# Start-up of the first feed-forward stage: earlier first silu and gating product, with the first output-weight split moved from the vector engine to GPSIMD

A Trainium2 kernel in raw Bass, reviewed for correctness before it was run.

## The reference

~~~python
import math
import jax, jax.numpy as jnp
from jax import lax
import numpy as np
D_MODEL = 1024
BATCH = 1
SEQ = 256
DEPTH = 2
N_MIXERS = 2
N_CONV_LAYERS = (DEPTH + 1) // 2
N_ATTN_LAYERS = DEPTH // 2
D_FF = 2816
CONV_WIDTH = 3
HEAD_DIM = 64
N_Q_HEADS = D_MODEL // HEAD_DIM
N_KV_HEADS = 4
GROUP = N_Q_HEADS // N_KV_HEADS
WINDOW = 128
BLOCK = 128
ROPE_THETA = 10000.0
RMS_EPS = 1e-6
kernel_name = "hybrid_shortconv_swa_sink_macaron"
def rmsnorm(x, g):
    x32 = x.astype(jnp.float32)
    y = x32 * lax.rsqrt(jnp.mean(x32 * x32, axis=-1, keepdims=True) + RMS_EPS)
    return y.astype(x.dtype) * g
def swiglu(x, w_in, w_out):
    gate, up = jnp.split(x @ w_in, 2, axis=-1)
    return (jax.nn.silu(gate) * up) @ w_out
def short_conv_mixer(h, w_in, conv_k, w_out):
    S = h.shape[1]
    gate_b, gate_c, u = jnp.split(h @ w_in, 3, axis=-1)
    z = gate_c * u
    zp = jnp.pad(z, ((0, 0), (CONV_WIDTH - 1, 0), (0, 0)))
    conv = conv_k[0] * zp[:, 0:S]
    for tap in range(1, CONV_WIDTH):
        conv = conv + conv_k[tap] * zp[:, tap:tap + S]
    return (gate_b * conv) @ w_out
def rope_tables(positions, dtype):
    inv_freq = ROPE_THETA ** (-jnp.arange(0, HEAD_DIM, 2, dtype=jnp.float32) / HEAD_DIM)
    ang = positions.astype(jnp.float32)[..., None] * inv_freq
    return jnp.cos(ang)[:, :, None, :].astype(dtype), jnp.sin(ang)[:, :, None, :].astype(dtype)
def apply_rope(t, cos, sin):
    t1, t2 = jnp.split(t, 2, axis=-1)
    return jnp.concatenate([t1 * cos - t2 * sin, t2 * cos + t1 * sin], axis=-1)
def banded_keys(t, nb):
    B = t.shape[0]
    tb = t.reshape(B, nb, BLOCK, N_KV_HEADS, HEAD_DIM)
    prev = jnp.concatenate([jnp.zeros_like(tb[:, :1]), tb[:, :-1]], axis=1)
    return jnp.concatenate([prev, tb], axis=2)
def sliding_window_attention(h, positions, w_qkv, sinks, w_o):
    B, S, _ = h.shape
    nb = S // BLOCK
    qkv = h @ w_qkv
    q, k, v = jnp.split(qkv, [N_Q_HEADS * HEAD_DIM, (N_Q_HEADS + N_KV_HEADS) * HEAD_DIM], axis=-1)
    q = q.reshape(B, S, N_Q_HEADS, HEAD_DIM)
    k = k.reshape(B, S, N_KV_HEADS, HEAD_DIM)
    v = v.reshape(B, S, N_KV_HEADS, HEAD_DIM)
    cos, sin = rope_tables(positions, h.dtype)
    q = apply_rope(q, cos, sin)
    k = apply_rope(k, cos, sin)
    qb = q.reshape(B, nb, BLOCK, N_KV_HEADS, GROUP, HEAD_DIM)
    kw = banded_keys(k, nb)
    vw = banded_keys(v, nb)
    scale = 1.0 / math.sqrt(HEAD_DIM)
    s = jnp.einsum('bnqkgd,bnskd->bnkgqs', qb, kw).astype(jnp.float32) * scale
    qi = jnp.arange(BLOCK)[:, None]
    kj = jnp.arange(2 * BLOCK)[None, :]
    dist = qi + BLOCK - kj
    in_band = (dist >= 0) & (dist < WINDOW)
    blk = jnp.arange(nb)[:, None, None]
    mask = in_band[None] & ((blk > 0) | (kj >= BLOCK)[None])
    s = jnp.where(mask[None, :, None, None], s, jnp.finfo(jnp.float32).min)
    sink = jnp.broadcast_to(sinks.astype(jnp.float32).reshape(1, 1, N_KV_HEADS, GROUP, 1, 1),
                            s.shape[:-1] + (1,))
    p = jax.nn.softmax(jnp.concatenate([s, sink], axis=-1), axis=-1)[..., :-1].astype(h.dtype)
    o = jnp.einsum('bnkgqs,bnskd->bnqkgd', p, vw).reshape(B, S, N_Q_HEADS * HEAD_DIM)
    return o @ w_o
def setup_inputs(seed: int = 0) -> dict:
    key = jax.random.key(seed)
    ks = jax.random.split(key, 20)
    D, F = D_MODEL, D_FF
    qkv_w = (N_Q_HEADS + 2 * N_KV_HEADS) * HEAD_DIM
    def nrm(k, shape, fan_in):
        return jax.random.normal(k, shape, jnp.float32) * (fan_in ** -0.5)
    def gain(k, shape):
        return 1.0 + 0.05 * jax.random.normal(k, shape, jnp.float32)
    x = jax.random.normal(ks[0], (BATCH, SEQ, D), jnp.float32)
    positions = jnp.broadcast_to(jnp.arange(SEQ, dtype=jnp.int32)[None, :], (BATCH, SEQ))
    return {
        "x": x,
        "positions": positions,
        "ln_ff1": gain(ks[1], (DEPTH, D)),
        "w_ff1_in": nrm(ks[2], (DEPTH, D, 2 * F), D),
        "w_ff1_out": nrm(ks[3], (DEPTH, F, D), F),
        "ln_mix": gain(ks[4], (DEPTH, D)),
        "ln_ff2": gain(ks[5], (DEPTH, D)),
        "w_ff2_in": nrm(ks[6], (DEPTH, D, 2 * F), D),
        "w_ff2_out": nrm(ks[7], (DEPTH, F, D), F),
        "conv_w_in": nrm(ks[8], (N_CONV_LAYERS, D, 3 * D), D),
        "conv_kernel": nrm(ks[9], (N_CONV_LAYERS, CONV_WIDTH, D), CONV_WIDTH),
        "conv_w_out": nrm(ks[10], (N_CONV_LAYERS, D, D), D),
        "attn_w_qkv": nrm(ks[11], (N_ATTN_LAYERS, D, qkv_w), D),
        "attn_sinks": 0.5 * jax.random.normal(ks[12], (N_ATTN_LAYERS, N_Q_HEADS), jnp.float32),
        "attn_w_o": nrm(ks[13], (N_ATTN_LAYERS, N_Q_HEADS * HEAD_DIM, D), N_Q_HEADS * HEAD_DIM),
        "ln_final": gain(ks[14], (D,)),
    }
def reference(x, positions, ln_ff1, w_ff1_in, w_ff1_out, ln_mix, ln_ff2, w_ff2_in, w_ff2_out,
              conv_w_in, conv_kernel, conv_w_out, attn_w_qkv, attn_sinks, attn_w_o, ln_final):
    for i in range(DEPTH):
        x = x + 0.5 * swiglu(rmsnorm(x, ln_ff1[i]), w_ff1_in[i], w_ff1_out[i])
        h = rmsnorm(x, ln_mix[i])
        j = i // N_MIXERS
        if i % N_MIXERS == 0:
            x = x + short_conv_mixer(h, conv_w_in[j], conv_kernel[j], conv_w_out[j])
        else:
            x = x + sliding_window_attention(h, positions, attn_w_qkv[j], attn_sinks[j], attn_w_o[j])
        x = x + 0.5 * swiglu(rmsnorm(x, ln_ff2[i]), w_ff2_in[i], w_ff2_out[i])
    return rmsnorm(x, ln_final)
_drawn_inputs = setup_inputs
def setup_inputs(seed=0):
    import zlib
    import numpy as np
    out = dict(_drawn_inputs(seed))
    spreads = {}
    factors = {'attn_sinks': 8.0}
    for name, (base, spread) in spreads.items():
        noise = np.random.default_rng([zlib.crc32(name.encode()), seed]).standard_normal(out[name].shape)
        drawn = base * np.exp(spread * noise) if base else spread * noise
        out[name] = __import__('jax').numpy.asarray(drawn.astype(out[name].dtype))
    for name, factor in factors.items():
        out[name] = (out[name] * factor).astype(out[name].dtype)
    return out
~~~

## The kernel before

This version passed the check below.

Parts that the change does not touch are left out, as marked.

~~~python
from contextlib import ExitStack
import math
import numpy as np
import concourse.bass as bass
from concourse import mybir
F32 = mybir.dt.float32
F32R = mybir.dt.float32r
I32 = mybir.dt.int32
ALU = mybir.AluOpType
ACT = mybir.ActivationFunctionType
AX = mybir.AxisListType
P = 128
D = 1024
SEQ = 256
NT = SEQ // P
KD = D // P
F = 2816
UNIT = 256
NJ = F // UNIT
W = 512
HALF = KD // 2
HD = 64
NKV = 4
NQ = 16
EPS = 1e-6
THETA = 10000.0
NEG = -3.4028234663852886e38
FF, CONV, ATTN = "ff", "conv", "attn"
STAGES = [FF, CONV, FF, FF, ATTN, FF]
IN_UNITS = {FF: NJ, CONV: 3 * D // W, ATTN: (NQ + 2 * NKV) * HD // W}
OUT_UNITS = {FF: NJ, CONV: D // UNIT, ATTN: D // UNIT}
IN_BASE = [sum(IN_UNITS[k] for k in STAGES[:s]) for s in range(len(STAGES) + 1)]
OUT_BASE = [sum(OUT_UNITS[k] for k in STAGES[:s]) for s in range(len(STAGES) + 1)]
FF_INDEX = {0: 0, 2: 1, 3: 2, 5: 3}
WARM_UP = 7
PIECES = 4
LOOP_FROM, LOOP_TURNS = 2, 4
Q = 32
CONV_COLS = [D, 2 * D, D + W, 2 * D + W, 0, W]
ATTN_COLS = [NQ * HD, 0, W]
GAIN_ROWS = len(STAGES) * KD
CONV_ROWS = 3 * KD
# ... lines 43 to 57 left out
GROUPS = 12
BATCH_LAST = [1, 5, 7, 11]
# ... lines 60 to 65 left out
def build(nc, x_in, positions, ln_ff1, w_ff1_in, w_ff1_out, ln_mix, ln_ff2, w_ff2_in, w_ff2_out,
# ... lines 67 to 71 left out
    with ExitStack() as ctx:
        def sb(name, shape, dt=F32):
            return ctx.enter_context(nc.sbuf_tensor(name, shape, dt))
        def sem(name):
            return ctx.enter_context(nc.semaphore(name))
        raw_in = sb("raw_in", [P, KD, W])
        raw_out = sb("raw_out", [P, 2, D])
        in_hi = sb("in_hi", [P, 2, KD, W], F32R)
        in_lo = sb("in_lo", [P, 2, KD, W], F32R)
        out_hi = sb("out_hi", [P, 2, 2, D], F32R)
        out_lo = sb("out_lo", [P, 2, 2, D], F32R)
        x = sb("x", [P, NT, D])
        xT_hi = sb("xT_hi", [P, KD, SEQ], F32R)
# ... lines 85 to 106 left out
        mean_sq = sb("mean_sq", [P, 2 * 7])
        rstd = sb("rstd", [P, 2 * 7])
        fin_sq = sb("fin_sq", [P, 3])
        minus_half = sb("minus_half", [P, 1])
# ... lines 111 to 124 left out
        PAD = SEQ + 2
# ... lines 126 to 142 left out
        acc = [[ctx.enter_context(nc.psum_tensor(f"acc{t}{h}", [P, W], F32)) for h in range(2)] for t in range(NT)]
        proj = [ctx.enter_context(nc.psum_tensor(f"proj{t}", [P, W], F32)) for t in range(NT)]
        tp = [ctx.enter_context(nc.psum_tensor(f"tp{i}", [P, W], F32)) for i in range(2)]
# ... lines 146 to 165 left out
        in_lo_done = sem("in_lo_done")
        out_hi_done = sem("out_hi_done")
        out_lo_done = sem("out_lo_done")
        proj_done = sem("proj_done")
        out_used = sem("out_used")
# ... lines 171 to 182 left out
        h_ready = sem("h_ready")
        hT_ps = sem("hT_ps")
        hT_moved = sem("hT_moved")
        hT_hi_done = sem("hT_hi_done")
# ... lines 187 to 236 left out
        def _(sp):
            def load_in(u, s, col, up=None, pieces=range(PIECES), to=raw_in, free=True, landed=in_landed):
                src = w_in[s].rearrange("(k p) n -> p k n", p=P)
                for q in pieces:
                    if free:
                        sp.wait_ge(in_lo_done, PIECES * (u - 1) + q + 1)
                    ks = slice(2 * q, 2 * q + 2)
                    if up is None:
                        sp.dma_start(raw_in[:, ks, :], src[:, ks, bass.ds(col, W)]).then_inc(in_landed[q], 32)
                    else:
# ... lines 247 to 249 left out
            def load_out(o, s, row):
                for h in range(2):
                    if not isinstance(o, int) or o >= 1:
                        sp.wait_ge(out_lo_done, 2 * (o - 1) + h + 1)
                    sp.dma_start(raw_out[:, h, :], w_out[s][bass.ds(row + h * P, P), :]).then_inc(out_landed[h], 16)
            def first_in(s):
                if s == len(STAGES):
                    return
                col = {FF: 0, CONV: CONV_COLS[0], ATTN: ATTN_COLS[0]}[STAGES[s]]
                load_in(IN_BASE[s], s, col, F if STAGES[s] == FF else None)
            sp.dma_start(x[:, 0, :], x_in[0, 0:P, :]).then_inc(x_landed[0], 16)
            load_in(0, 0, 0, F, (0, 1), free=False, landed=first_landed)
# ... lines 262 to 294 left out
                    load_out(o + 1, s, UNIT)
                    first_in(s + 1)
                    load_out(o + 2, s, 2 * UNIT)
                    load_out(o + 3, s, 3 * UNIT)
                    sp.wait_ge(out_used, OUT_BASE[s + 1])
                    sp.dma_start(g_fin, ln_final.partition_broadcast(P)).then_inc(g_fin_landed, 16)
            sp.wait_ge(fin_first, 1)
            sp.dma_start(out[0, 0:P, :], fin[:, 0, :]).then_inc(stored, 16)
            sp.wait_ge(fin_right, 1)
            sp.dma_start(out[0, P:2 * P, W:D], fin[:, 1, W:D]).then_inc(stored, 16)
            sp.wait_ge(stored, 16 * (NT + 1))
        @block.gpsimd
        def _(pool):
            pool.memset(ident[:, :], 0.0).then_inc(ident_ready, 1)
            pool.wait_ge(ident_ready, 1)
            pool.affine_select(out=ident[:, :], in_=ident[:, :], compare_op=ALU.not_equal, fill=1.0, base=0,
                               pattern=[[-1, P]], channel_multiplier=1).then_inc(ident_ready, 1)
            pool.memset(minus_half[:, :], -0.5).then_inc(consts_ready, 1)
            pool.memset(band[:, :], 0.0).then_inc(consts_ready, 1)
            pool.wait_ge(consts_ready, 2)
            pool.affine_select(out=band[:, :], in_=band[:, :], compare_op=ALU.is_ge, fill=NEG, base=-1,
                               pattern=[[1, 2 * P]], channel_multiplier=-1).then_inc(consts_ready, 1)
            pool.wait_ge(consts_ready, 3)
            pool.affine_select(out=band[:, :], in_=band[:, :], compare_op=ALU.is_ge, fill=NEG, base=P,
                               pattern=[[-1, 2 * P]], channel_multiplier=1).then_inc(consts_ready, 1)
            def rope_sums(n):
                heads = NKV if n < 2 else 8
                a = rope_cos[:, 0:heads * HD].rearrange("p (h e d) -> p h e d", h=heads, e=2)
                b = rope_sin[:, 0:heads * HD].rearrange("p (h e d) -> p h e d", h=heads, e=2)
                pool.wait_ge(rope_ab, n + 1)
                if n >= 4:
                    pool.wait_ge(qk_ps, n - 1)
                tok = k_tok[:, n, :] if n < 2 else q_tok[:, n % 2, :]
                to = tok.rearrange("p (h e d) -> p h e d", h=heads, e=2)
                pool.tensor_tensor(to[:, :, 0, :], a[:, :, 0, :], b[:, :, 1, :], ALU.subtract).then_inc(rope_out, 1)
                pool.tensor_tensor(to[:, :, 1, :], a[:, :, 1, :], b[:, :, 0, :], ALU.add).then_inc(rope_out, 1)
            for m in range(len(STAGES) + 1):
                for t in range(NT if m < len(STAGES) else 1):
                    i = 2 * m + t
                    pool.wait_ge(sq_ready, i + 1)
                    pool.tensor_scalar(mean_sq[:, i:i + 1], sq_sum[:, i:i + 1], 1.0 / D, EPS,
                                       ALU.mult, ALU.add).then_inc(mean_ready, 1)
                    pool.wait_ge(mean_ready, i + 1)
                    pool.tensor_tensor(rstd[:, i:i + 1], mean_sq[:, i:i + 1], minus_half[:, :],
                                       ALU.pow).then_inc(rstd_ready, 1)
                if m < len(STAGES) and STAGES[m] == CONV:
                    pool.memset(z_feat[:, :, 0:2], 0.0).then_inc(pads_ready, 1)
                if m < len(STAGES) and STAGES[m] == ATTN:
                    for n in range(6):
                        rope_sums(n)
            last = 2 * len(STAGES) + 1
            pool.wait_ge(fin_sq_ready, 1)
            pool.tensor_scalar(fin_sq[:, 2:3], fin_sq[:, 0:1], EPS, None, ALU.add).then_inc(fin_eps_ready, 1)
            pool.wait_ge(fin_mean_ready, 1)
            pool.tensor_tensor(rstd[:, last:last + 1], mean_sq[:, last:last + 1], minus_half[:, :],
                               ALU.pow).then_inc(fin_rstd_ready, 1)
        @block.scalar
        def _(act):
            def split_in(u, slot, pieces, raw=raw_in):
                for q in pieces:
                    if isinstance(u, int) and u == 0:
                        act.wait_ge(first_landed[q], 32)
                    else:
                        act.wait_ge(in_landed[q], 32 * u)
                    if q == 0 and (not isinstance(u, int) or u >= 2):
                        act.wait_ge(proj_done, 2 * (u - 1))
                    act.activation(in_hi[:, slot, 2 * q:2 * q + 2, :], raw[:, 2 * q:2 * q + 2, :],
                                   ACT.Copy).then_inc(in_hi_done, 1)
            def split_out(o, slot, halves=(0, 1)):
                for h in halves:
                    act.wait_ge(out_landed[h], 16 * (o + 1))
                    if h == 0 and (not isinstance(o, int) or o >= 2):
                        act.wait_ge(out_used, o - 1)
                    act.activation(out_hi[:, slot, h, :], raw_out[:, h, :], ACT.Copy).then_inc(out_hi_done, 1)
            def split_late_out(s, n, halves=(0, 1)):
                slot = (IN_BASE[s + 1] - 1) % 2
                for h in halves:
# ... lines 372 to 375 left out
                    act.activation(in_hi[:, slot, k:k + 2, :],
                                   raw_out[:, h, :].rearrange("p (k n) -> p k n", k=2), ACT.Copy).then_inc(out_hi_done, 1)
            def norm_hi(m, t):
                for half in range(2):
# ... lines 380 to 383 left out
            def squares(m, t):
# ... lines 385 to 387 left out
                    act.wait_ge(x_ready, 4 * (m - 1) + 2 * t + 2)
                i = 2 * m + t
                if i >= 1:
                    act.wait_ge(sq_ready, i)
                act.activation(gated[:, :], x[:, t, :], ACT.Square, accum_out=sq_sum[:, i:i + 1]).then_inc(sq_ready, 1)
            def silu(c, u, t, first_of=None):
                act.wait_ge(proj_done, 2 * u + t + 1)
                if first_of is not None:
                    act.wait_ge(rstd_ready, 2 * first_of + t + 1)
                    act.wait_ge(sq_ready, 2 * first_of + 2)
                act.activation(silu_buf[:, t, :], proj[t][:, 0:UNIT], ACT.Silu,
                               scale=rstd_col[0][:, t:t + 1]).then_inc(silu_done, 1)
            def hidden_hi(f, j, slot):
                act.wait_ge(hT_moved, (NJ - 1) * f + j + 1)
                act.activation(hT_hi[:, slot, :, :], hT_f[:, :, :], ACT.Copy).then_inc(hT_hi_done, 1)
            def last_hidden_hi(f, slot):
                act.wait_ge(hT_ps, f + 1)
                act.activation(hT_hi[:, slot, :, :].rearrange("p k n -> p (k n)"), tp[0][:, :],
                               ACT.Copy).then_inc(hT_hi_done, 1)
            def first_hi(half):
                act.wait_ge(x0g_ready, half + 1)
                ks = slice(half * HALF, (half + 1) * HALF)
                act.activation(xT_hi[:, ks, 0:P], x0g[:, ks, :], ACT.Copy).then_inc(x0_hi_done, 1)
            for n, g in enumerate(gains):
                act.dma_start(rows[n * 2 * KD:(n + 1) * 2 * KD, :],
                              g.rearrange("l (k p) -> (l k) p", p=P)).then_inc(rows_landed if n else first_rows_landed, 16)
            act.dma_start(rows[GAIN_ROWS:GAIN_ROWS + CONV_ROWS, :],
                          conv_kernel[0].rearrange("w (k p) -> (w k) p", p=P)).then_inc(rows_landed, 16)
            rstd_col = [None]
            act.wait_ge(consts_ready, 1)
            act.activation(warm[:, :], minus_half[:, :], ACT.Silu)
            split_in(0, 0, (0, 1))
            squares(0, 0)
            norm_hi(0, 1)
            split_in(0, 0, (2, 3))
            squares(0, 1)
            for half in range(2):
                first_hi(half)
            for s, kind in enumerate(STAGES):
                u, o, m = IN_BASE[s], OUT_BASE[s], s
                rstd_col[0] = rstd[:, 2 * m:2 * m + 2]
                next_u = IN_BASE[s + 1] if s + 1 < len(STAGES) else None
                if kind == FF:
                    f, c = FF_INDEX[s], NJ * FF_INDEX[s]
                    if s > 0 and STAGES[s - 1] != FF:
                        act.wait_ge(out_used, o)
                    raw = raw_in if s > 0 else raw_next
                    split_in(u + 1, (u + 1) % 2, (0, 1), raw)
                    silu(c, u, 0, m)
                    split_in(u + 1, (u + 1) % 2, (2, 3), raw)
                    silu(c, u, 1, m)
                    split_out(o, o % 2)
                    if s == 3:
                        act.wait_ge(trig_arg, 1)
                        act.activation(sin_t[:, :, :], angle[:, :, :], ACT.Sin).then_inc(trig_ready, 1)
                        act.activation(cos_t[:, :, :], turns[:, :, :], ACT.Sin).then_inc(trig_ready, 1)
                    def middle(j, par):
                        hidden_hi(f, j - 1, (c + par + 1) % 2)
                        silu(c + j, u + j, 0)
                        split_in(u + j + 1, (u + par + 1) % 2, (0, 1, 2))
                        silu(c + j, u + j, 1)
                        split_in(u + j + 1, (u + par + 1) % 2, (3,))
                        split_out(o + j, (o + par) % 2)
                    middle(1, 1)
                    with act.Fori(0, LOOP_TURNS) as i:
                        for b in range(2):
                            middle(LOOP_FROM + 2 * i + b, b)
                    j = NJ - 1
                    hidden_hi(f, j - 1, (c + j - 1) % 2)
                    silu(c + j, u + j, 0)
                    split_out(o + j, (o + j) % 2)
                    if next_u:
                        split_in(next_u, next_u % 2, (0,))
                    silu(c + j, u + j, 1)
                    last_hidden_hi(f, (c + j) % 2)
                    if next_u:
                        split_in(next_u, next_u % 2, (1, 2, 3))
                    if next_u and STAGES[s + 1] == ATTN:
                        split_out(OUT_BASE[s + 1], OUT_BASE[s + 1] % 2)
                elif kind == CONV:
                    def c_rows(n, q, t):
                        act.wait_ge(proj_done, 2 * (u + q) + t + 1)
                        if n == 0:
                            act.wait_ge(rstd_ready, 2 * m + t + 1)
                        if 1 <= n <= 2:
# ... lines 473 to 475 left out
                        act.activation(c_tok[:, t, :], proj[t][:, :], ACT.Copy,
                                       scale=rstd_col[0][:, t:t + 1]).then_inc(c_ready, 1)
                    def y_hi_conv(half, t):
                        act.wait_ge(y_f_ready, 2 * half + t + 1)
# ... lines 480 to 488 left out
                    unit(2, everything)
                    split_out(o, o % 2)
                    unit(3, everything)
                    c_rows(1, 2, 0)
                    c_rows(1, 2, 1)
                    unit(4, everything)
                    split_out(o + 1, (o + 1) % 2)
                    unit(5, everything)
                    c_rows(2, 4, 0)
# ... lines 498 to 508 left out
                else:
                    def v_rows(t):
                        act.wait_ge(proj_done, 2 * u + t + 1)
                        act.wait_ge(rstd_ready, 2 * m + t + 1)
                        act.activation(v_tok[:, t, :], proj[t][:, 256:512], ACT.Copy,
                                       scale=rstd_col[0][:, t:t + 1]).then_inc(v_ready, 1)
                    def qk_hi(n):
                        act.wait_ge(qk_ps, n + 1)
# ... lines 517 to 564 left out
                    probs_out(0)
                    split_out(o + 1, (o + 1) % 2)
                    exps(2)
                    probs_out(1)
# ... lines 569 to 615 left out
            act.wait_ge(xg_ready, 1)
            act.activation(fin[:, 0, :], fin[:, 0, :], ACT.Copy, scale=rstd[:, 2 * last:2 * last + 1]).then_inc(fin_first, 1)
            act.wait_ge(fin_rstd_ready, 1)
            act.wait_ge(xg_ready, 2)
            act.activation(fin[:, 1, 0:W], fin[:, 1, 0:W], ACT.Copy,
                           scale=rstd[:, 2 * last + 1:2 * last + 2]).then_inc(fin_left, 1)
            act.wait_ge(fin_left, 1)
            act.dma_start(out[0, P:2 * P, 0:W], fin[:, 1, 0:W]).then_inc(stored, 16)
        @block.vector
        def _(dve):
# ... lines 626 to 630 left out
            def split_in(u, slot, pieces, raw=raw_in):
                for q in pieces:
                    dve.wait_ge(in_hi_done, PIECES * u + q + 1)
                    dve.tensor_tensor(in_lo[:, slot, 2 * q:2 * q + 2, :], raw[:, 2 * q:2 * q + 2, :],
                                      in_hi[:, slot, 2 * q:2 * q + 2, :].bitcast(F32),
                                      ALU.subtract).then_inc(in_lo_done, 1)
            def split_out(o, slot, halves=(0, 1)):
                for h in halves:
                    dve.wait_ge(out_hi_done, 2 * o + h + 1)
                    dve.tensor_tensor(out_lo[:, slot, h, :], raw_out[:, h, :], out_hi[:, slot, h, :].bitcast(F32),
                                      ALU.subtract).then_inc(out_lo_done, 1)
            def split_late_out(s, n, halves=(0, 1)):
                slot = (IN_BASE[s + 1] - 1) % 2
                for h in halves:
                    dve.wait_ge(out_hi_done, 2 * (OUT_BASE[s] + n) + h + 1)
                    k = late_out_at(n, h)
                    dve.tensor_tensor(in_lo[:, slot, k:k + 2, :],
                                      raw_out[:, h, :].rearrange("p (k n) -> p k n", k=2),
                                      in_hi[:, slot, k:k + 2, :].bitcast(F32),
                                      ALU.subtract).then_inc(out_lo_done, 1)
            def residual(m, t, scale, halves=(0, 1)):
                for half in halves:
# ... lines 653 to 672 left out
            def norm_rest(m, t):
                for half in range(2):
# ... lines 675 to 677 left out
                    dve.tensor_tensor(xT_lo[:, ks, ts], pair[:, half, :].rearrange("p (k n) -> p k n", k=HALF),
                                      xT_hi[:, ks, ts].bitcast(F32), ALU.subtract).then_inc(xT_lo_done, 1)
            def hidden(c, t, after=None):
                dve.wait_ge(silu_done, 2 * c + t + 1)
                if after is not None:
                    dve.wait_ge(*after)
                dve.scalar_tensor_tensor(out=hid_buf[:, t, :], in0=proj[t][:, UNIT:2 * UNIT],
                                         scalar=rstd_col[0][:, t:t + 1], in1=silu_buf[:, t, :],
                                         op0=ALU.mult, op1=ALU.mult).then_inc(h_ready, 1)
            def move_hidden(c):
# ... lines 688 to 694 left out
            def hidden_lo(c, slot):
                dve.wait_ge(hT_hi_done, c + 1)
                dve.tensor_tensor(hT_lo[:, slot, :, :], hT_f[:, :, :],
                                  hT_hi[:, slot, :, :].bitcast(F32), ALU.subtract).then_inc(hT_lo_done, 1)
            def last_hidden_lo(c, slot):
                dve.wait_ge(hT_hi_done, c + 1)
                dve.tensor_tensor(hT_lo[:, slot, :, :].rearrange("p k n -> p (k n)"), tp[0][:, :],
                                  hT_hi[:, slot, :, :].rearrange("p k n -> p (k n)").bitcast(F32),
                                  ALU.subtract).then_inc(hT_lo_done, 1)
            def rope_angles():
                dve.wait_ge(pos_landed, 48)
                step(dve.tensor_copy(pos_f[:, :], pos_i[:, :]))
                for t in range(NT):
                    step(dve.tensor_scalar(angle[:, t, :], freq[:, :], pos_f[:, t:t + 1], None, ALU.mult))
                magic = 1.5 * 2.0 ** 23
                step(dve.tensor_scalar(turns[:, :, :], angle[:, :, :], 1.0 / (2 * math.pi), magic, ALU.mult, ALU.add))
                step(dve.tensor_scalar(turns[:, :, :], turns[:, :, :], -magic, None, ALU.add))
                for part in two_pi_parts(4, 8):
                    step(dve.scalar_tensor_tensor(out=angle[:, :, :], in0=turns[:, :, :], scalar=-part,
                                                  in1=angle[:, :, :], op0=ALU.mult, op1=ALU.add))
                top = 3.1415925
                step(dve.tensor_scalar(angle[:, :, :], angle[:, :, :], top, -top, ALU.min, ALU.max))
                step(dve.scalar_tensor_tensor(out=turns[:, :, :], in0=angle[:, :, :], scalar=-1.0,
                                              in1=angle[:, :, :], op0=ALU.mult, op1=ALU.max))
                dve.tensor_scalar(turns[:, :, :], turns[:, :, :], -1.0, math.pi / 2, ALU.mult, ALU.add).then_inc(trig_arg, 1)
                dve.tensor_scalar(neg_sink[:, :], sink[:, :], -1.0, None, ALU.mult).then_inc(vec_step, 1)
                steps[0] += 1
            rstd_col = [None]
            def first_gain(half):
                dve.wait_ge(xT_ps, half + 1)
                ks = slice(half * HALF, (half + 1) * HALF)
                dve.tensor_tensor(x0g[:, ks, :], tp4[half], gain_of(0, half), ALU.mult).then_inc(x0g_ready, 1)
            def first_lo(half):
                dve.wait_ge(x0_hi_done, half + 1)
                ks = slice(half * HALF, (half + 1) * HALF)
                dve.tensor_tensor(xT_lo[:, ks, 0:P], x0g[:, ks, :], xT_hi[:, ks, 0:P].bitcast(F32),
                                  ALU.subtract).then_inc(x0_lo_done, 1)
            dve.memset(warm_src, 1.0).then_inc(warm_ready, 1)
            dve.wait_ge(cols_ps, 1)
            dve.tensor_copy(cols[:, 0:2 * KD], proj[1][:, 0:2 * KD]).then_inc(cols_ready, 1)
            dve.wait_ge(cols_ready, 1)
            first_gain(0)
            first_gain(1)
            dve.wait_ge(cols_ps, 2)
            dve.tensor_copy(cols[:, 2 * KD:], proj[1][:, 2 * KD:GAIN_ROWS + CONV_ROWS]).then_inc(cols_ready, 1)
            dve.wait_ge(cols_ready, 2)
            split_in(0, 0, (0, 1))
            norm_lo(0, 1)
            split_in(0, 0, (2, 3))
            for half in range(2):
                first_lo(half)
            for s, kind in enumerate(STAGES):
                u, o, m = IN_BASE[s], OUT_BASE[s], s
                rstd_col[0] = rstd[:, 2 * m:2 * m + 2]
                next_u = IN_BASE[s + 1] if s + 1 < len(STAGES) else None
                if kind == FF:
                    f, c = FF_INDEX[s], NJ * FF_INDEX[s]
                    raw = raw_in if s > 0 else raw_next
                    split_in(u + 1, (u + 1) % 2, (0, 1), raw)
                    hidden(c, 0, (hT_ps, f) if f else None)
                    split_in(u + 1, (u + 1) % 2, (2, 3), raw)
                    hidden(c, 1)
                    move_hidden(c)
                    split_out(o, o % 2)
                    def middle(j, par):
                        hidden_lo(c + j - 1, (c + par + 1) % 2)
                        hidden(c + j, 0, (hT_moved, (NJ - 1) * f + j))
                        split_in(u + j + 1, (u + par + 1) % 2, (0, 1, 2))
                        hidden(c + j, 1)
                        split_in(u + j + 1, (u + par + 1) % 2, (3,))
                        split_out(o + j, (o + par) % 2)
                        move_hidden(c + j)
                    middle(1, 1)
                    with dve.Fori(0, LOOP_TURNS) as i:
                        for b in range(2):
                            middle(LOOP_FROM + 2 * i + b, b)
                    if s == 2:
                        rope_angles()
                    j = NJ - 1
                    hidden_lo(c + j - 1, (c + j - 1) % 2)
                    hidden(c + j, 0, (hT_moved, (NJ - 1) * f + j))
                    split_out(o + j, (o + j) % 2)
                    if next_u:
                        split_in(next_u, next_u % 2, (0,))
                    hidden(c + j, 1)
                    last_hidden_lo(c + j, (c + j) % 2)
                    if next_u:
                        split_in(next_u, next_u % 2, (1, 2, 3))
                elif kind == CONV:
                    def z_rows(half, q, t):
                        dve.wait_ge(proj_done, 2 * (u + q) + t + 1)
                        dve.wait_ge(c_ready, 2 * half + t + 1)
                        if half == 1:
                            dve.wait_ge(z_feat_ready, 1)
                        dve.scalar_tensor_tensor(out=z_tok[:, t, :], in0=proj[t][:, :],
                                                 scalar=rstd_col[0][:, t:t + 1], in1=c_tok[:, t, :],
                                                 op0=ALU.mult, op1=ALU.mult).then_inc(z_ready, 1)
                    def z_to_features(half):
                        dve.wait_ge(z_ready, 2 * half + 2)
                        ks = slice(half * HALF, (half + 1) * HALF)
# ... lines 795 to 800 left out
                    def taps(half):
                        dve.wait_ge(z_feat_ready, half + 1)
                        dve.wait_ge(pads_ready, 1)
                        for tap in range(3):
                            for n in range(HALF):
# ... lines 806 to 808 left out
                                if tap == 0:
                                    dve.tensor_scalar(to, src, cols[:, at:at + 1], None,
                                                      ALU.mult).then_inc(conv_step, 1)
                                else:
# ... lines 813 to 823 left out
                    def y_lo_conv(half, t):
                        ks, ts = slice(half * HALF, (half + 1) * HALF), slice(t * P, (t + 1) * P)
                        dve.wait_ge(y_hi_done, 2 * half + t + 1)
                        dve.tensor_tensor(y_lo[:, ks, ts], pair[:, t, :].rearrange("p (k n) -> p k n", k=HALF),
                                          y_hi[:, ks, ts].bitcast(F32), ALU.subtract).then_inc(y_lo_done, 1)
                    def unit(q, pieces):
                        split_in(u + q, (u + q) % 2, pieces)
# ... lines 831 to 836 left out
                    z_to_features(0)
                    split_out(o, o % 2)
                    unit(4, everything)
                    z_rows(1, 3, 0)
                    taps(0)
                    z_rows(1, 3, 1)
                    unit(5, everything)
                    split_out(o + 1, (o + 1) % 2)
                    z_to_features(1)
                    y_rows(0, 0)
# ... lines 847 to 860 left out
                else:
# ... lines 862 to 875 left out
                    def qk_lo(n):
                        dve.wait_ge(qk_hi_done, n + 1)
                        t = n % 2
                        for of in range(2):
                            rows_of = slice(of * HD, (of + 1) * HD)
                            if n >= 2:
                                q = qT[n // 2 - 1][t]
                                last = dve.tensor_tensor(q[(1 - of) * HD:(2 - of) * HD, of::2, :], qk4[n][rows_of, :, :],
                                                         q[rows_of, of::2, :].bitcast(F32), ALU.subtract)
                            else:
                                ts = slice(t * P, (t + 1) * P)
                                for to in range(2):
                                    last = dve.tensor_tensor(kT_lo[to * HD:(to + 1) * HD, of::2, ts], qk4[n][rows_of, 0:2, :],
                                                             kT_hi[rows_of, of::2, ts].bitcast(F32), ALU.subtract)
                        last.then_inc(qkT_ready, 1)
                    def mask_max(g):
# ... lines 892 to 903 left out
                    def sink_args(b):
# ... lines 905 to 907 left out
                        dve.tensor_tensor(sink_arg[:, t, hs], neg_max[:, t, hs], neg_sink[:, hs],
                                          ALU.subtract).then_inc(sink_arg_ready, 1)
                    def normalise(b):
                        half, t = divmod(b, 2)
# ... lines 912 to 927 left out
                    def y_lo_attn(b):
# ... lines 929 to 931 left out
                        dve.tensor_tensor(y_lo[:, ks, ts], tp4[oT_ps[b]], y_hi[:, ks, ts].bitcast(F32),
                                          ALU.subtract).then_inc(y_lo_done, 1)
                    dve.wait_ge(trig_ready, 2)
                    for t in range(NT):
                        dve.wait_ge(rstd_ready, 2 * m + t + 1)
                        for table in (cos_t, sin_t):
                            dve.tensor_scalar(table[:, t, :], table[:, t, :], rstd_col[0][:, t:t + 1], None,
                                              ALU.mult).then_inc(tables_ready, 1)
                    def next_piece(q):
# ... lines 941 to 958 left out
                    mask_max(2)
                    split_out(o + 1, (o + 1) % 2)
                    mask_max(3)
                    normalise(0)
# ... lines 963 to 990 left out
                if s + 1 < len(STAGES):
                    for t in range(NT):
                        residual(m + 1, t, 0.5 if kind == FF else 1.0)
                        if t == 1 and STAGES[s + 1] == ATTN:
                            split_out(OUT_BASE[s + 1], OUT_BASE[s + 1] % 2)
                        norm_lo(m + 1, t)
            last = len(STAGES)
# ... lines 998 to 1017 left out
            dve.tensor_tensor(fin[:, 1, 0:W], x[:, 1, 0:W], g_fin[:, 0:W], ALU.mult).then_inc(xg_ready, 1)
            rstd_last = rstd[:, 2 * last + 1:2 * last + 2]
            dve.wait_ge(fin_rstd_ready, 1)
            dve.scalar_tensor_tensor(out=fin[:, 1, W:D], in0=x[:, 1, W:D], scalar=rstd_last,
                                     in1=g_fin[:, W:D], op0=ALU.mult, op1=ALU.mult).then_inc(fin_right, 1)
        @block.tensor
        def _(pe):
            def project(m, u, t, slot, ks=range(KD), first=False, fresh=False):
# ... lines 1026 to 1036 left out
                if KD - 1 in ks:
                    last.then_inc(proj_done, 1)
            def down(hi, lo, t, slot, kt, start, stop, passes=(0, 1, 2), late=None, halves=(0, 1)):
                w_hi, w_lo = (out_hi, out_lo) if late is None else (in_hi, in_lo)
                for n in passes:
                    a, w = ((hi, w_hi), (hi, w_lo), (lo, w_hi))[n]
                    for half in halves:
                        if late is None:
                            part = w[:, slot, kt, half * W:(half + 1) * W]
                        else:
# ... lines 1047 to 1064 left out
            def down_mixed(s, n, o, t, kts=(0, 1)):
# ... lines 1066 to 1068 left out
                for kt in kts:
                    pe.wait_ge(out_lo_done, 2 * (o + n) + kt + 1)
                    last = down(*(a[:, 2 * n + kt, t * P:(t + 1) * P] for a in (y_hi, y_lo)), t, slot, kt,
                                start=(n == 0 and kt == 0), stop=(n == 3 and kt == 1), late=late)
# ... lines 1073 to 1087 left out
            def transpose_hidden(c):
                pe.wait_ge(h_ready, 2 * c + 2)
                for kt in range(2):
                    for t in range(NT):
                        last = pe.transpose(tp[0][:, kt * SEQ + t * P:kt * SEQ + (t + 1) * P],
                                            hid_buf[:, t, kt * P:(kt + 1) * P], ident[:, :])
                last.then_inc(hT_ps, 1)
            def transpose_rows(rows_of, bank, done, blocks=HALF):
                for n in range(blocks):
# ... lines 1097 to 1120 left out
            for s, kind in enumerate(STAGES):
# ... lines 1122 to 1133 left out
                if kind == FF:
                    c = NJ * FF_INDEX[s]
                    def middle(j, par, start=False):
# ... lines 1137 to 1139 left out
                        pe.wait_ge(hT_lo_done, c + j)
                        pe.wait_ge(out_lo_done, 2 * (o + j))
                        for t in range(NT):
                            last = down_hidden(c + j - 1, o + j - 1, t, (c + par + 1) % 2, (o + par + 1) % 2, start=start)
# ... lines 1144 to 1154 left out
                    pe.wait_ge(hT_lo_done, c + j)
                    pe.wait_ge(out_lo_done, 2 * (o + j))
                    before = (c + j - 1, o + j - 1)
                    slots = ((c + j - 1) % 2, (o + j - 1) % 2)
# ... lines 1159 to 1162 left out
                    pe.wait_ge(hT_lo_done, c + j + 1)
                    pe.wait_ge(out_lo_done, 2 * (o + j + 1))
                    down_hidden(c + j, o + j, 0, (c + j) % 2, (o + j) % 2, stop=True).then_inc(acc_first, 1)
                    down_hidden(*before, 1, *slots, parts=range(2, 6)).then_inc(out_used, 1)
# ... lines 1167 to 1325 left out
_INS = ["x", "positions", "ln_ff1", "w_ff1_in", "w_ff1_out", "ln_mix", "ln_ff2", "w_ff2_in", "w_ff2_out",
        "conv_w_in", "conv_kernel", "conv_w_out", "attn_w_qkv", "attn_sinks", "attn_w_o", "ln_final"]
def kernel(**inputs):
# ... lines 1329 to 1335 left out
    for name, a in given.items():
        arrays[f"in_{name}"] = a
        args.append(nc.dram_tensor(f"in_{name}", a.shape, mybir.dt.from_np(a.dtype), kind="ExternalInput").ap())
    args.append(nc.dram_tensor("out_0", (1, SEQ, D), F32, kind="ExternalOutput").ap())
# ... lines 1340 to 1343 left out
~~~

## The change

The change shortens the first feed-forward stage's critical path. The scalar and vector engines form the first hidden tile as soon as its projection is finished, ahead of the late high/low split of token tile 0. The low half of output-weight unit 0 is computed on GPSIMD, which is idle after the first two rstd values, so the vector engine moves on sooner. Semaphore totals stay the same: GPSIMD supplies the first two `out_lo_done` increments and the vector engine all later ones.

~~~diff
--- before.py
+++ after.py
@@ -327,9 +327,16 @@
                 tok = k_tok[:, n, :] if n < 2 else q_tok[:, n % 2, :]
                 to = tok.rearrange("p (h e d) -> p h e d", h=heads, e=2)
                 pool.tensor_tensor(to[:, :, 0, :], a[:, :, 0, :], b[:, :, 1, :], ALU.subtract).then_inc(rope_out, 1)
                 pool.tensor_tensor(to[:, :, 1, :], a[:, :, 1, :], b[:, :, 0, :], ALU.add).then_inc(rope_out, 1)
+            def split_out(o, slot):
+                for h in range(2):
+                    pool.wait_ge(out_hi_done, 2 * o + h + 1)
+                    pool.tensor_tensor(out_lo[:, slot, h, :], raw_out[:, h, :], out_hi[:, slot, h, :].bitcast(F32),
+                                       ALU.subtract).then_inc(out_lo_done, 1)
             for m in range(len(STAGES) + 1):
+                if m == 1:
+                    split_out(0, 0)
                 for t in range(NT if m < len(STAGES) else 1):
                     i = 2 * m + t
                     pool.wait_ge(sq_ready, i + 1)
                     pool.tensor_scalar(mean_sq[:, i:i + 1], sq_sum[:, i:i + 1], 1.0 / D, EPS,
@@ -420,8 +427,10 @@
             squares(0, 0)
             norm_hi(0, 1)
             split_in(0, 0, (2, 3))
             squares(0, 1)
+            rstd_col[0] = rstd[:, 0:2]
+            silu(0, 0, 0, 0)
             for half in range(2):
                 first_hi(half)
             for s, kind in enumerate(STAGES):
                 u, o, m = IN_BASE[s], OUT_BASE[s], s
@@ -432,9 +441,10 @@
                     if s > 0 and STAGES[s - 1] != FF:
                         act.wait_ge(out_used, o)
                     raw = raw_in if s > 0 else raw_next
                     split_in(u + 1, (u + 1) % 2, (0, 1), raw)
-                    silu(c, u, 0, m)
+                    if s > 0:
+                        silu(c, u, 0, m)
                     split_in(u + 1, (u + 1) % 2, (2, 3), raw)
                     silu(c, u, 1, m)
                     split_out(o, o % 2)
                     if s == 3:
@@ -740,8 +750,10 @@
             dve.wait_ge(cols_ready, 2)
             split_in(0, 0, (0, 1))
             norm_lo(0, 1)
             split_in(0, 0, (2, 3))
+            rstd_col[0] = rstd[:, 0:2]
+            hidden(0, 0)
             for half in range(2):
                 first_lo(half)
             for s, kind in enumerate(STAGES):
                 u, o, m = IN_BASE[s], OUT_BASE[s], s
@@ -750,13 +762,15 @@
                 if kind == FF:
                     f, c = FF_INDEX[s], NJ * FF_INDEX[s]
                     raw = raw_in if s > 0 else raw_next
                     split_in(u + 1, (u + 1) % 2, (0, 1), raw)
-                    hidden(c, 0, (hT_ps, f) if f else None)
+                    if s > 0:
+                        hidden(c, 0, (hT_ps, f) if f else None)
                     split_in(u + 1, (u + 1) % 2, (2, 3), raw)
                     hidden(c, 1)
                     move_hidden(c)
-                    split_out(o, o % 2)
+                    if s > 0:
+                        split_out(o, o % 2)
                     def middle(j, par):
                         hidden_lo(c + j - 1, (c + par + 1) % 2)
                         hidden(c + j, 0, (hT_moved, (NJ - 1) * f + j))
                         split_in(u + j + 1, (u + par + 1) % 2, (0, 1, 2))
~~~

## The check

The check is the build for the chip, then a run in the instruction-level simulator with its race detector on. The run must end, and the outputs must be finite and agree with the reference within bounds. The ways it can end:

A. it passes
B. a data race: two accesses to the same memory (SBUF, PSUM or DRAM) that nothing orders, a PSUM bank conflict among them
C. a semaphore race: a wait that different increments can meet, or an increment or clear that is not ordered with a wait and can change what the wait sees
D. deadlock or hang: instructions wait on each other for ever, whether the build finds the cycle, the simulator stops, or the run times out
E. NaN or inf turns up in an output or on the way
F. wrong values: finite, but they differ from the reference by more than the check allows
G. a read of memory that was never written or still holds another tile's data, or an access out of bounds
H. the build refuses the kernel: no space, an operand or instruction that the hardware rules do not allow, or a check of the builder such as low-precision accumulation
I. the chip stops the program with an error

## The review, before the run

**Early silu and hidden.**
- `silu(0, 0, 0, 0)` waits for `proj_done` 1, `rstd_ready` 1 and `sq_ready` 2. Both `squares` calls precede it on the scalar engine, and GPSIMD's m=0 work does not depend on the moved code.
- The danger is a cycle if tile 0's first projection reads `xT_hi[:, ks, 0:P]`, because `first_hi` now follows the silu. That projection is not shown.
- The separate `x0g`, `first_landed` and `raw_next`, and the already late `first_hi`, suggest a direct fp32 product of `x0g` and `raw_in`. On that reading there is no cycle.
- `silu_done` and `h_ready` keep their order: t=0, then t=1.
- `hidden(0, 0)` gets `rstd` ordering through `silu_done`. Its old `after` argument was None for f=0, so no wait is lost.

**GPSIMD placement.** `split_out(0, 0)` runs after both m=0 rstd values. `out_hi_done` 1 and 2 come from the scalar engine after `silu(c, u, 1, m)`, which waits on GPSIMD only for `rstd_ready` 2. There is no cycle. Shapes match the vector version, and no PSUM operand reaches GPSIMD.

**Totals on `out_lo_done`.** There are two increments per unit, as before. The vector engine skips unit 0 only when s is 0, so no wait runs short.

**Identity of the increments on `out_lo_done`.** This place deserves the least trust. Before, one in-order engine made every increment, so value 2 always meant unit 0, half 1. Now GPSIMD makes P(0,0) and P(0,1), and the vector engine makes V(1,0), V(1,1) and so on.

What holds V(1,0) behind P(0,1)?
- V(1,0) waits for `out_hi_done` 3, from the scalar engine's `split_out(o + 1)` half 0.
- That waits for `out_landed[0]` 32. The `out_used` wait applies only for o >= 2, so unit 1 skips it.
- The DMA behind it is `load_out(1)` half 0, whose wait is `2 * (o - 1) + h + 1` = 1. P(0,0) alone meets it.
- Earlier vector work in `middle(1, 1)` hangs on `hT_hi_done`, `hT_moved`, `silu_done` and `in_hi_done`. The visible waits give no link to P(0,1). The PE's `out_lo_done` wait of 2 guards the down product, and unit 1's projection very likely precedes it.
- Only SP order could help. If `load_out(1)` came before `load_in(2)`, the scalar engine's split of unit 2 would carry SP's wait for 2. The consumers take in(2) before out(1), so the loads are probably issued in that order and the link is absent.

P(0,1) and V(1,0) are therefore concurrent, and the count can reach 2 as P(0,0)+P(0,1) or as P(0,0)+V(1,0). Two waits for 2 are affected:
- SP before `load_out(1)` half 1. If V(1,0) meets it, the DMA overwrites `raw_out[:, 1, :]` while GPSIMD may still read it.
- PE `pe.wait_ge(out_lo_done, 2 * (o + j))` at j=1. If V(1,0) meets it, the PE may read `out_lo[:, 0, 1, :]` before GPSIMD writes it.

Timing probably hides this. The Trainium skill's "GPSIMD Engine Reference" gives 4497 ns for a 2048-element fp32 add, so 1024 elements take roughly 2.2 µs. V(1,0) needs a half-megabyte DMA and a scalar copy first. A detector that works from ordering does not accept timing. V(1,1) is safe, because its load follows SP's wait for 2.

**Later reuse.** The vector engine rewrites `out_lo` slot 0 at unit 2, behind `out_used` 1. That ordering also rests on the ambiguous PE wait.

**Numerics.** The same fp32 subtraction goes to the same F32R destination. Values should agree if ordering holds.

A separate GPSIMD semaphore, or making V(1,0) wait for GPSIMD's second half, would remove the ambiguity.

Chances: A 16%, B 10%, C 62%, D 6%, E 1%, F 1%, G 1%, H 2%, I 1%.

Forecast: C

## The result

The version failed with a semaphore race.

~~~text
SemaphoreRace: DVE (I-1797) increments semaphore 123:out_lo_done from 2 to 3 and is not ordered after SP (I-6179)'s wait for it >= 2, which can be met by Pool (I-681) (incremented it to 2) and also by this update: on hardware the wait may pass after either.
~~~

## The repair

A later version passed the same check. Against the failing version:

~~~diff
--- before.py
+++ after.py
@@ -770,18 +770,20 @@
                     move_hidden(c)
                     if s > 0:
                         split_out(o, o % 2)
                     def middle(j, par):
                         hidden_lo(c + j - 1, (c + par + 1) % 2)
                         hidden(c + j, 0, (hT_moved, (NJ - 1) * f + j))
                         split_in(u + j + 1, (u + par + 1) % 2, (0, 1, 2))
                         hidden(c + j, 1)
                         split_in(u + j + 1, (u + par + 1) % 2, (3,))
+                        if s == 0 and isinstance(j, int):
+                            dve.wait_ge(out_lo_done, 2)
                         split_out(o + j, (o + par) % 2)
                         move_hidden(c + j)
                     middle(1, 1)
                     with dve.Fori(0, LOOP_TURNS) as i:
                         for b in range(2):
                             middle(LOOP_FROM + 2 * i + b, b)
                     if s == 2:
                         rope_angles()
                     j = NJ - 1
~~~

## Why

**The lines.** The change lets two engines increment `out_lo_done`. GPSIMD runs `split_out(0, 0)`, whose two trips end in `.then_inc(out_lo_done, 1)`. The vector engine skips its unit 0 through `if s > 0:` and makes every later increment. Call them P(0,0), P(0,1) on GPSIMD and V(1,0), V(1,1) on the vector engine. The old waits, which only count, were left as they were.

**Which events the tool names.** GPSIMD brings the count to 1 and then 2. The vector engine's first increment in the program is h=0 of `split_out(o + j, (o + par) % 2)` in `middle(1, 1)` of stage 0. That is V(1,0), the step "from 2 to 3". SP's shown waits on this semaphore for output loads ask for `2 * (o - 1) + h + 1`, which is 2 at o=1, h=1. That wait guards the reload of `raw_out[:, 1, :]`.

**Why the wait is ambiguous.** V(1,0) has this chain behind it:
1. The vector engine's `dve.wait_ge(out_hi_done, 2 * o + h + 1)` asks for 3.
2. The scalar engine makes that increment after `act.wait_ge(out_landed[h], 16 * (o + 1))`, which asks for 32.
3. The load that supplies it is `load_out` for o=1, h=0. SP's wait there asks for 1.
4. P(0,0) alone satisfies 1.

So V(1,0) comes after P(0,0), but this chain says nothing of P(0,1). The count can reach 2 as P(0,0)+P(0,1) or as P(0,0)+V(1,0). The simulated run took the first order; the tool reports that the second is possible too. Before the change one in-order engine made all increments, so 2 always meant unit 0, half 1.

In the bad order SP issues the load into `raw_out[:, 1, :]` while GPSIMD's second subtraction may still read it. The PE's `pe.wait_ge(out_lo_done, 2 * (o + j))` at j=1 also asks for 2; it has the same weakness if the PE projects unit 1 before that wait, in lines not shown, since V(1,0) follows `hidden(c + j, 1)`, which needs that projection. The tool names only SP's wait.

**The repair.** The two added lines are the whole cure:
`if s == 0 and isinstance(j, int):`
`dve.wait_ge(out_lo_done, 2)`

They stand before the first vector increment in program order. At that point only GPSIMD can have incremented the semaphore, so 2 can only mean P(0,0) and P(0,1). V(1,0) is then always the third. Every wait for 2, SP's and the PE's, has one meaning again.

The added wait does not put V(1,0) after SP's wait; it orders the increments among themselves. The check passed, so that was enough. It is a real ordering between engines, not only a silenced report.

`s == 0` limits it to the stage where GPSIMD takes part. `isinstance(j, int)` picks `middle(1, 1)` and leaves out the `Fori` trips, which follow it in the same engine's order and need no wait of their own.

**What has nothing to do with it.** The early `silu(0, 0, 0, 0)` and `hidden(0, 0)` stay in the repaired version, which ran to its end with right values. They cause neither this race nor a deadlock.

**Not settled.** The order of SP's loads, part of the PE's code and part of the simulator's timing are not in evidence. Whether the PE's wait would have been reported next was not run.

## On a chip

It could do harm: if V(1,0) overtook P(0,1), SP could load over `raw_out[:, 1, :]` during GPSIMD's read, and the PE, if its projection of unit 1 precedes its wait, could use `out_lo[:, 0, 1, :]` too early; either could give wrong numbers without an error. By the rates in the Trainium skill's "GPSIMD Engine Reference" and "DMA: Bandwidth & Descriptors", P(0,1) takes about 2.2 µs while V(1,0) needs a 512 KiB load of about 3 µs plus two further operations, so the good order is likely but nothing enforces it. This rests on the code and those rates; no chip run is shown.

## The review in hindsight

The review named the fault, the semaphore, the two increments and SP's wait, and chose the right letter. The deciding step was to ask "What holds V(1,0) behind P(0,1)?" and to follow the waits back until one was met by "P(0,0) alone". Its second remedy, "making V(1,0) wait for GPSIMD's second half", is the repair that was made.

It left the order of SP's loads as "probably" and said which order would have closed the gap; the result shows that no such link exists.

One sentence was too loose: "V(1,1) is safe, because its load follows SP's wait for 2." It holds for that one wait, which V(1,1) cannot meet. It does not put V(1,1) behind P(0,1), because the argument just above it shows that SP's wait for 2 may pass on V(1,0). In that order V(1,1) could bring the count to 3 with P(0,1) still outstanding. The forecast did not depend on it.

## What to carry to other kernels

When part of a job moves to another engine but keeps the same counting semaphore, equal totals are not enough. For each wait value, list which increments could make up that count, and, where the new engine's increments are meant to come first, look for a chain that orders its last increment before the old engine's first. If there is none, one remedy is to make the second engine wait for the first engine's full count before its own first increment, as the repair did; check that this wait closes no cycle, and recheck every wait on the semaphore.
